# A change to a kernel

A Trainium2 kernel in Tile. Each change is traced through the code before it is run; then its result is given, and at the end why.

## The inputs

From the reference program:

~~~python
D_MODEL = 1024
BATCH = 1
SEQ = 512
DEPTH = 2
N_A_LAYERS = DEPTH // 2
N_B_LAYERS = DEPTH - N_A_LAYERS
LRU_WIDTH = D_MODEL
LRU_BLOCKS = 8
LRU_BLOCK_W = LRU_WIDTH // LRU_BLOCKS
CONV_WIDTH = 4
LRU_C = 8.0
HEAD_DIM = 128
Q_HEADS = D_MODEL // HEAD_DIM
KV_HEADS = 2
Q_PER_KV = Q_HEADS // KV_HEADS
DILATION_GROUPS = ((128, 1), (512, 4), (2048, 16))
N_GROUPS = len(DILATION_GROUPS)
ATT_BLOCK = 128
ROPE_DIM = HEAD_DIM // 4
ROPE_THETA = 500000.0
FFN_HIDDEN = -(-8 * D_MODEL // (3 * 256)) * 256
EPS = 1e-6
NEG_INF = -1e30
kernel_name = "yoco_rglru_dilated_swa_hybrid"
_drawn_inputs = setup_inputs
def setup_inputs(seed: int = 0) -> dict:
    key = jax.random.key(seed)
    ks = jax.random.split(key, 32)
    def nrm(k, shape, fan_in):
        return jax.random.normal(k, shape, jnp.float32) * (fan_in ** -0.5)
    def gain(k, shape):
        return 1.0 + 0.05 * jax.random.normal(k, shape, jnp.float32)
    def bias(k, shape):
        return 0.01 * jax.random.normal(k, shape, jnp.float32)
    nA, nB = N_A_LAYERS, N_B_LAYERS
    a8 = jax.random.uniform(ks[9], (nA, LRU_WIDTH), jnp.float32, 0.9, 0.999)
    a0 = a8 ** (1.0 / LRU_C)
    lam = jnp.log(a0) - jnp.log1p(-a0)
    return {
        "x": jax.random.normal(ks[0], (BATCH, SEQ, D_MODEL), jnp.float32),
        "positions": jnp.broadcast_to(jnp.arange(SEQ, dtype=jnp.int32)[None, :], (BATCH, SEQ)),
        "a_norm": gain(ks[1], (nA, D_MODEL)),
        "a_w_in": nrm(ks[2], (nA, D_MODEL, 2 * LRU_WIDTH), D_MODEL),
        "a_conv_w": nrm(ks[3], (nA, CONV_WIDTH, LRU_WIDTH), CONV_WIDTH),
        "a_conv_b": bias(ks[4], (nA, LRU_WIDTH)),
        "a_gate_a_w": nrm(ks[5], (nA, LRU_BLOCKS, LRU_BLOCK_W, LRU_BLOCK_W), LRU_BLOCK_W),
        "a_gate_a_b": bias(ks[6], (nA, LRU_WIDTH)),
        "a_gate_x_w": nrm(ks[7], (nA, LRU_BLOCKS, LRU_BLOCK_W, LRU_BLOCK_W), LRU_BLOCK_W),
        "a_gate_x_b": bias(ks[8], (nA, LRU_WIDTH)),
        "a_lambda": lam,
        "a_w_out": nrm(ks[10], (nA, LRU_WIDTH, D_MODEL), LRU_WIDTH),
        "a_ffn_norm": gain(ks[11], (nA, D_MODEL)),
        "a_ffn_w_in": nrm(ks[12], (nA, D_MODEL, 2 * FFN_HIDDEN), D_MODEL),
        "a_ffn_w_out": nrm(ks[13], (nA, FFN_HIDDEN, D_MODEL), FFN_HIDDEN),
        "kv_norm": gain(ks[14], (D_MODEL,)),
        "w_kv": nrm(ks[15], (D_MODEL, N_GROUPS * 2 * KV_HEADS * HEAD_DIM), D_MODEL),
        "k_norm": gain(ks[16], (N_GROUPS, HEAD_DIM)),
        "b_norm": gain(ks[17], (nB, D_MODEL)),
        "b_w_q": nrm(ks[18], (nB, D_MODEL, N_GROUPS * Q_HEADS * HEAD_DIM), D_MODEL),
        "b_q_norm": gain(ks[19], (nB, N_GROUPS, HEAD_DIM)),
        "b_w_o": nrm(ks[20], (nB, Q_HEADS * HEAD_DIM, D_MODEL), Q_HEADS * HEAD_DIM),
        "b_ffn_norm": gain(ks[21], (nB, D_MODEL)),
        "b_ffn_w_in": nrm(ks[22], (nB, D_MODEL, 2 * FFN_HIDDEN), D_MODEL),
        "b_ffn_w_out": nrm(ks[23], (nB, FFN_HIDDEN, D_MODEL), FFN_HIDDEN),
    }
def setup_inputs(seed=0):
    import zlib
    import numpy as np
    out = dict(_drawn_inputs(seed))
    spreads = {}
    factors = {'a_gate_a_b': 8.0,
     'a_gate_x_b': 8.0,
     'kv_norm': 6.101,
     'k_norm': 8.0,
     'b_norm': 8.0,
     'b_q_norm': 8.0,
     'b_ffn_norm': 7.789}
    for name, (base, spread) in spreads.items():
        noise = np.random.default_rng([zlib.crc32(name.encode()), seed]).standard_normal(out[name].shape)
        drawn = base * np.exp(spread * noise) if base else spread * noise
        out[name] = __import__('jax').numpy.asarray(drawn.astype(out[name].dtype))
    for name, factor in factors.items():
        out[name] = (out[name] * factor).astype(out[name].dtype)
    return out
~~~

## The kernel

This version passes the check below.

~~~python
import itertools
import math
import numpy as np
import concourse.bass as bass
from concourse import mybir
F32 = mybir.dt.float32
F32R = mybir.dt.float32r
BF16 = mybir.dt.bfloat16
I32 = mybir.dt.int32
AF = mybir.ActivationFunctionType
ALU = mybir.AluOpType
PSUM = bass.MemoryType.PSUM
D = 1024
T = 512
KB = 8
HID = 2816
HB = HID // 128
EPS = 1e-6
NEG = 1e30
MAGIC = 12582912.0
INV_FREQ = [1.0, 0.44036659598350525, 0.1939227432012558, 0.08539710193872452,
            0.03760603070259094, 0.016560440883040428, 0.007292664609849453,
            0.0032114461064338684, 0.0014142135623842478, 0.0006227724370546639,
            0.00027424818836152554, 0.00012076973507646471, 5.3182957344688475e-05,
            2.34199997066753e-05, 1.0313385246263351e-05, 4.541670477919979e-06]
C_AN, C_AF, C_KV, C_BN, C_BF, C_CB, C_GA, C_GX, C_LAM, C_CW = [8 * i for i in range(10)]
N_PAR = C_CW + 32
def _three(v):
    a = round(v * 512.0) / 512.0
    b = round((v - a) * 2097152.0) / 2097152.0
    return a, b, v - a - b
def behind(tc, inst, f):
    tc.add_manual_dep(inst.ins, f.ins.name, mybir.DependencyInfo(
        mybir.DependencyClass.NoSync, mybir.DependencyReason.DATA), reason="order")
class Pool:
    def __init__(self, pool):
        self.pool = pool
    def tile(self, shape, dtype, **k):
        n = shape[-1]
        step = 64 // (2 if dtype == BF16 else 4)
        if math.prod(shape[1:]) % step:
            n = -(-n // step) * step
        return self.pool.tile([*shape[:-1], n], dtype, **k)[..., :shape[-1]]
class Stream:
    def __init__(self, tc, nc, pool, pieces, ahead_load, ahead_split):
        self.tc, self.nc, self.pool, self.pieces = tc, nc, pool, pieces
        self.al, self.asp = ahead_load, ahead_split
        self.raw, self.parts = {}, {}
        self.nl = self.ns = self.cut = 0
        self.hold = {}
    def _load(self, i):
        ap = self.pieces[i][0]
        r = self.pool.tile([128, 1024], F32, name=f"wr{i}", tag="wr", bufs=2)
        w = ap.shape[-1]
        self.raw[i] = (r, w)
        return [lambda c=c, q=q: q.dma_start(r[:, c], ap[:, c]) for c, q in
                itertools.zip_longest(self._cuts(i, w), self.queues if i < self.cut else (), fillvalue=self.nc.sync)]
    def _cuts(self, i, w):
        return [slice(0, 256), slice(256, 512), slice(512, 1024)] if i < self.cut else [slice(0, w)]
    def _split(self, i):
        nc = self.nc
        r, w = self.raw.pop(i)
        hi = self.pool.tile([128, 1024], F32R, name=f"wh{i}", tag="wh")
        lo = self.pool.tile([128, 1024], F32R, name=f"wl{i}", tag="wl")
        self.parts[i] = (hi, lo)
        def do(c):
            with self.tc.high_priority():
                nc.scalar.copy(hi[:, c], r[:, c])
                kind = self.pieces[i][1]
                if kind == "dma":
                    nc.scalar.mul(lo[:, c], r[:, c], -1.0)
                    nc.gpsimd.dma_start(lo[:, c], self.pieces[i][0][:, c], accum_op=ALU.add)
                else:
                    eng = nc.gpsimd if kind == "pool" else nc.vector
                    a = eng.tensor_tensor(lo[:, c], r[:, c], hi[:, c].bitcast(F32), ALU.subtract)
                    if i in self.hold:
                        behind(self.tc, a, self.hold[i])
        return [lambda c=c: do(c) for c in self._cuts(i, w)]
    def start(self, n, *queues):
        self.cut = self.nl = self.ns = n
        self.queues = queues
        loads, splits = zip(*[(self._load(i), self._split(i)) for i in range(n)])
        return [[x[j] for x in y] for y in (loads, splits) for j in range(3)]
    def load_to(self, i):
        while self.nl < min(len(self.pieces), i + 1):
            for step in self._load(self.nl):
                step()
            self.nl += 1
    def prefetch(self, i):
        n = len(self.pieces)
        self.load_to(i + self.al)
        while self.ns < min(n, i + self.asp + 1):
            for step in self._split(self.ns):
                step()
            self.ns += 1
    def get(self, i):
        self.prefetch(i)
        return self.parts.pop(i)
def trunk(tc, A, out):
    nc = tc.nc
    V, S, G, PE = nc.vector, nc.scalar, nc.gpsimd, nc.tensor
    def mm3(ps, w, x, first, last):
        (wh, wl), (xh, xl) = w, x
        PE.matmul(ps, wh, xh, start=first, stop=False)
        PE.matmul(ps, wh, xl, start=False, stop=False)
        PE.matmul(ps, wl, xh, start=False, stop=last)
    pieces = []
    def add_pieces(aps, kind="", but=0):
        start = len(pieces)
        pieces.extend((a, "" if but and i % but == 0 else kind) for i, a in enumerate(aps))
        return start
    lru_order = [8, 9, 10, 11, 12, 13, 14, 15, 0, 1, 2, 3, 4, 5, 6, 7]
    p_in = add_pieces([A["w_in"][m] for m in lru_order[:4]])
    add_pieces([A["w_in"][m] for m in lru_order[4:15]], "dma", 3)
    add_pieces([A["w_in"][m] for m in lru_order[15:]])
    p_aout = add_pieces([A["a_out"][m] for m in range(8)])
    def ffn_pieces(wi, wo):
        a = add_pieces([A[wi][b] for j in range(HB) for b in (j, HB + j)])
        b = add_pieces([A[wo][m][:, c0:c1] for m in range(8) for c0, c1 in ((0, 1024), (1024, 2048), (2048, 2816))])
        return a, b
    p_f1 = ffn_pieces("f1_in", "f1_out")
    p_kv = add_pieces([A["w_kv"][i] for i in range(12)])
    p_q = add_pieces([A["w_q"][i] for i in (*range(24), *range(20, 24))], "dma")
    p_o = add_pieces([A["w_o"][i] for i in range(8)], "dma")
    p_f2 = ffn_pieces("f2_in", "f2_out")
    with tc.tile_pool(name="keep", bufs=1) as kp, tc.tile_pool(name="wts", bufs=3) as wp, \
            tc.tile_pool(name="ps", bufs=1, space=PSUM) as pp:
        kp, wp = Pool(kp), Pool(wp)
        ws = Stream(tc, nc, wp, pieces, 2, 1)
        def bank(tag="mm", name="ps"):
            return pp.tile([128, 512], F32, name=name, tag=tag, bufs={"mm": 4, "PT": 2}.get(tag, 1))
        h = [kp.tile([128, T], F32, name=f"h{k}") for k in range(KB)]
        xh = [kp.tile([128, T], F32R, name=f"xh{k}") for k in range(KB)]
        xl = [kp.tile([128, T], F32R, name=f"xl{k}") for k in range(KB)]
        par = kp.tile([128, 128], F32, name="par")[:, :N_PAR]
        ident = kp.tile([128, 128], F32, name="ident")
        ones = kp.tile([128, 128], F32, name="ones")
        ssum = kp.tile([128, T], F32, name="ssum")
        def run(steps):
            for step in steps:
                step()
        G.memset(ones, 1.0)
        load_a, load_b, load_c, *splits = ws.start(2, nc.scalar)
        nc.sync.dma_start(par, A["par"])
        run(load_a)
        for k in range(KB):
            nc.sync.dma_start(h[k], A["x"][k])
            run({1: load_b, 3: load_c}.get(k, ()))
        G.memset(ident, 0.0)
        G.affine_select(ident, ident, pattern=[[-1, 128]], compare_op=ALU.not_equal, fill=1.0,
                        base=0, channel_multiplier=1)
        def rsqrt(v, pool, tag):
            w = v.shape[-1]
            y = pool.tile([128, w], F32, name=tag + "y", tag=tag + "y")
            a = pool.tile([128, w], F32, name=tag + "a", tag=tag + "a")
            V.tensor_scalar(y.bitcast(I32), v.bitcast(I32), -0.5, float(0x5F3759DF), ALU.mult, ALU.add)
            s = 0.375
            V.tensor_mul(a, y, v)
            V.scalar_tensor_tensor(a, a, -0.5 * s, y, ALU.mult, ALU.mult)
            V.scalar_tensor_tensor(y, a, 1.5 * s, y, ALU.add, ALU.mult)
            V.scalar_tensor_tensor(a, y, -1.0 / (s * s), v, ALU.mult, ALU.mult)
            V.tensor_mul(a, a, y)
            V.scalar_tensor_tensor(a, a, 10.0 / 3.0, a, ALU.add, ALU.mult)
            V.scalar_tensor_tensor(y, a, 5.0, y, ALU.add, ALU.mult)
            return y
        def split(src, gain, hi, lo):
            a = S.activation(hi, src, AF.Copy, scale=gain)
            V.scalar_tensor_tensor(lo, src, gain, hi.bitcast(F32), ALU.mult, ALU.subtract)
            return a
        def halve(src, hi, lo, eng=None):
            S.copy(hi, src)
            (eng or V).tensor_tensor(lo, src, hi.bitcast(F32), ALU.subtract)
        def squares(k, pool, tag="sq", bufs=1):
            if k == 0:
                S.activation(ssum, h[0], AF.Square)
            else:
                sq = pool.tile([128, T], F32, name="sq", tag=tag, bufs=bufs)
                S.activation(sq, h[k], AF.Square)
                return V.tensor_add(ssum, ssum, sq)
        def gain(c, k):
            return par[:, c + k:c + k + 1]
        def mean_squares(pool, views, tag):
            ps = bank("O")
            for j, v in enumerate(views):
                PE.matmul(ps[:, j:j + 1], v, ones[:, 0:1], start=True, stop=True)
            v = pool.tile([128, len(views)], F32, name=tag + "v", tag=tag + "v")
            V.tensor_scalar(v, ps[:, :len(views)], 1.0 / D, EPS, ALU.mult, ALU.add)
            return v, rsqrt(v, pool, tag)
        def norm_factors(pool):
            return mean_squares(pool, [ssum[:, 128 * n:128 * n + 128] for n in range(4)], "nr")[1]
        def norm_rows(pool, r, tag="sq", bufs=1, copy=S.copy, hold=None):
            dg = pool.tile([128, T], F32, name="dg", tag=tag, bufs=bufs)
            ps = bank("O")
            for n in range(4):
                a = V.tensor_scalar(dg[:, 128 * n:128 * n + 128], ident, r[:, n:n + 1], None, ALU.mult)
            if hold:
                ws.hold[hold] = a
            PE.matmul(ps, ones, dg, start=True, stop=True)
            rb = pool.tile([128, T], F32, name="rb", bufs=1)
            copy(rb, ps)
            return rb
        def out_proj(p0, nk, per, act_h, act_l, after):
            i = p0
            for m in range(8):
                ps = bank()
                parts = []
                for k in range(nk):
                    if k % per == 0:
                        parts = ws.get(i)
                        i += 1
                    c = (k % per) * 128
                    mm3(ps, (parts[0][:, c:c + 128], parts[1][:, c:c + 128]), (act_h[k], act_l[k]), k == 0, k == nk - 1)
                V.tensor_add(h[m], h[m], ps)
                after(m)
        with tc.tile_pool(name="lru", bufs=2) as lp, \
                tc.tile_pool(name="few", bufs=2) as ls:
            lp = Pool(lp)
            small = Pool(ls)
            warm = lp.tile([128, T], F32, name="warm", tag="y", bufs=4).bitcast(BF16)[:, :T]
            V.memset(warm, 1.0)
            idle = bank("S")
            for _ in range(9):
                PE.matmul(idle, warm[:, 0:128], warm, start=True, stop=True)
            for k in range(KB):
                with tc.high_priority():
                    a = split(h[k], gain(C_AN, k), xh[k], xl[k])
                    if k:
                        behind(tc, a, before)
                    before = a
                run(splits.pop(0) if k in (0, 1, 3) else ())
            def in_block(i, tag="mm", between=None):
                ps = bank(tag)
                wh, wl = ws.get(i)
                for k in range(KB):
                    c = slice(128 * k, 128 * k + 128)
                    mm3(ps, (wh[:, c], wl[:, c]), (xh[k], xl[k]), k == 0, k == KB - 1)
                    if k == 2 and between:
                        between()
                return ps
            parts = [ws.get(0), ws.get(1)]
            first = [bank(), bank()]
            for k in range(KB):
                c = slice(128 * k, 128 * k + 128)
                for ps, (wh, wl) in zip(first, parts):
                    mm3(ps, (wh[:, c], wl[:, c]), (xh[k], xl[k]), k == 0, k == KB - 1)
            gw = [lp.tile([128, 1024], F32, name=f"gw{i}", bufs=1) for i in range(2)]
            for g in range(2):
                nc.sync.dma_start(gw[g], A["gates"][g])
            with tc.high_priority():
                for k in range(KB):
                    ws.hold[3] = squares(k, lp, "q", 3)
            norm = []
            def soon(fn, *args):
                with tc.high_priority():
                    norm.append(fn(*args))
            first.append(in_block(2, between=lambda: soon(norm_factors, small)))
            first.append(in_block(3, between=lambda: soon(norm_rows, lp, norm[0], "q", 3, V.tensor_copy, 4)))
            rb = norm[1]
            first.append(in_block(4, "PT"))
            lam = par[:, C_LAM:C_LAM + 8]
            sp4, nsp8 = (small.tile([128, 8], F32, name=n, bufs=1) for n in ("sp4", "nsp8"))
            l1 = small.tile([128, 8], F32, name="l1", bufs=1)
            l2 = small.tile([128, 8], F32, name="l2", bufs=1)
            l3 = small.tile([128, 8], F32, name="l3", bufs=1)
            V.scalar_tensor_tensor(l1, lam, -1.0, lam, ALU.mult, ALU.max)
            S.activation(l1, l1, AF.Exp, scale=-1.0)
            V.tensor_scalar(l2, l1, 2.0, None, ALU.add)
            V.reciprocal(l2, l2)
            V.tensor_mul(l1, l1, l2)
            V.tensor_mul(l2, l1, l1)
            V.tensor_scalar(l3, l2, 1.0 / 15.0, 1.0 / 13.0, ALU.mult, ALU.add)
            for c in (11, 9, 7, 5, 3, 1):
                V.tensor_mul(l3, l3, l2)
                V.tensor_scalar(l3, l3, 1.0 / c, None, ALU.add)
            V.tensor_mul(l3, l3, l1)
            V.tensor_scalar(sp4, lam, -1.0, 0.0, ALU.mult, ALU.max)
            V.scalar_tensor_tensor(sp4, l3, 2.0, sp4, ALU.mult, ALU.add)
            V.tensor_scalar(nsp8, sp4, -8.0, None, ALU.mult)
            V.tensor_scalar(sp4, sp4, 4.0, None, ALU.mult)
            def perm(t):
                return t.rearrange("q (n i p) -> q n p i", n=4, i=32, p=4)
            def mine(t):
                return t.rearrange("q (n p i) -> q n p i", n=4, p=4, i=32)
            hgh = [lp.tile([128, T], F32R, name=f"hgh{k}", bufs=1) for k in range(KB)]
            hgl = [lp.tile([128, T], F32R, name=f"hgl{k}", bufs=1) for k in range(KB)]
            gated = [lp.tile([128, T], F32, name=f"gated{k}", bufs=1) for k in range(KB)]
            rate, tau, runs, done = [None] * 4, [None] * 4, [], []
            def act_order(inst):
                for f in runs:
                    behind(tc, inst, f)
            def end_run():
                runs[:], done[:] = done, []
            def x_block(b, ps):
                xp = lp.tile([128, 640], F32, name="xp", bufs=2)[:, :T + 4]
                G.memset(xp[:, 0:3], 0.0)
                V.tensor_tensor(perm(xp[:, 3:3 + T]), mine(ps), mine(rb), ALU.mult)
                xc = lp.tile([128, T], F32, name="xc", bufs=5)
                cw = [par[:, C_CW + 4 * b + j:C_CW + 4 * b + j + 1] for j in range(4)]
                S.activation(xc, xp[:, 0:T], AF.Identity, bias=gain(C_CB, b), scale=cw[0])
                for j in range(1, 4):
                    V.scalar_tensor_tensor(xc, xp[:, j:j + T], cw[j], xc, ALU.mult, ALU.add)
                return b, xc
            def x_gates(b, xc):
                c = slice(128 * b, 128 * b + 128)
                pr, pi = bank("SO"[b % 2]), bank("PT")
                PE.matmul(pr, gw[0][:, c], xc, start=True, stop=True)
                PE.matmul(pi, gw[1][:, c], xc, start=True, stop=True)
                sl = slice(T * (b % 2), T * (b % 2) + T)
                if b % 2 == 0:
                    rate[b // 2] = lp.tile([128, 2 * T], F32, name="rate", bufs=4)
                    tau[b // 2] = lp.tile([128, 2 * T], F32, name="tau", bufs=4)
                r = rate[b // 2][:, sl]
                act_order(S.activation(r, pr, AF.Sigmoid, bias=gain(C_GA, b)))
                ig = lp.tile([128, T], F32, name="ig")
                act_order(S.activation(ig, pi, AF.Sigmoid, bias=gain(C_GX, b)))
                done.append(S.activation(tau[b // 2][:, sl], r, AF.Tanh, scale=sp4[:, b:b + 1]))
                V.tensor_tensor(gated[b], ig, xc, ALU.mult)
            def decays(half):
                end_run()
                for b in range(4 * half, 4 * half + 4):
                    a = rate[b // 2][:, T * (b % 2):T * (b % 2) + T]
                    done.append(S.activation(a, a, AF.Exp, scale=nsp8[:, b:b + 1]))
                    act_order(done[-1])
                end_run()
                for t in tau[2 * half:2 * half + 2]:
                    done.append(S.activation(t, t, AF.Sqrt))
                    act_order(done[-1])
                end_run()
            def recur(b):
                a, t = (x[b // 2][:, T * (b % 2):T * (b % 2) + T] for x in (rate, tau))
                V.scalar_tensor_tensor(gated[b], a, 1.0, gated[b], ALU.add, ALU.mult)
                V.tensor_tensor(gated[b], gated[b], t, ALU.mult)
                V.tensor_tensor_scan(gated[b], a, gated[b], 0.0, ALU.mult, ALU.add)
            def y_block(b, ps):
                y = lp.tile([128, T], F32, name="y", bufs=4)
                V.tensor_tensor(y, ps, rb, ALU.mult)
                return b, y
            def y_gate(b, y):
                z = lp.tile([128, T], F32, name="z", tag="xc", bufs=5)
                act_order(S.activation(perm(z), mine(y), AF.Gelu_apprx_tanh))
                V.tensor_tensor(z, z, gated[b], ALU.mult)
                halve(z, hgh[b], hgl[b])
            xs, ys, decayed, ready = [], [], [], 0
            ws.asp = 2
            for i, m in enumerate(lru_order):
                ps = first.pop(0) if first else in_block(p_in + i)
                if i in (5, 6, 8, 9):
                    for _ in range(2):
                        b, xc = xs.pop(0)
                        x_gates(b, xc)
                    if b % 4 == 3:
                        decays(b // 4)
                        decayed += range(b - 3, b + 1)
                        ready += 1
                if m < 8:
                    ys.append(y_block(m, ps))
                else:
                    xs.append(x_block(m - 8, ps))
                if i not in (6, 9):
                    for b in decayed[:2]:
                        recur(decayed.pop(0))
                while ys and ready == 2 and ys[0][0] < 8 - len(decayed):
                    y_gate(*ys.pop(0))
            ws.asp = 1
            def end_a(m, ps):
                V.tensor_tensor(mine(h[m]), mine(h[m]), perm(ps), ALU.add)
                split(h[m], gain(C_AF, m), xh[m], xl[m])
                squares(m, lp, "q", 3)
            for ms in ((0, 1), *((m,) for m in range(2, 8))):
                parts = [ws.get(p_aout + m) for m in ms]
                first = [bank() for m in ms]
                for k in range(KB):
                    c = slice(128 * k, 128 * k + 128)
                    for ps, (wh, wl) in zip(first, parts):
                        mm3(ps, (wh[:, c], wl[:, c]), (hgh[k], hgl[k]), k == 0, k == KB - 1)
                for m, ps in zip(ms, first):
                    end_a(m, ps)
        def swiglu(fp, p, after):
            gh = [fp.tile([128, T], F32R, name=f"gh{j}", bufs=1) for j in range(HB)]
            gl = [fp.tile([128, T], F32R, name=f"gl{j}", bufs=1) for j in range(HB)]
            for j in range(HB):
                pair = []
                for i in range(2):
                    ps = bank()
                    wh, wl = ws.get(p[0] + 2 * j + i)
                    for k in range(KB):
                        c = slice(128 * k, 128 * k + 128)
                        mm3(ps, (wh[:, c], wl[:, c]), (xh[k], xl[k]), k == 0, k == KB - 1)
                    pair.append(ps)
                    if j == 0 and i == 0:
                        r = norm_factors(fp)
                if j == 0:
                    rb = norm_rows(fp, r)
                g = fp.tile([128, T], F32, name="g")
                u = fp.tile([128, T], F32, name="u")
                V.tensor_tensor(g, pair[0], rb, ALU.mult)
                S.activation(g, g, AF.Silu)
                V.tensor_tensor(u, pair[1], rb, ALU.mult)
                G.tensor_tensor(u, u, g, ALU.mult)
                halve(u, gh[j], gl[j])
            out_proj(p[1], HB, 8, gh, gl, after)
        with tc.tile_pool(name="tables", bufs=1) as rp:
            rp = Pool(rp)
            with tc.tile_pool(name="ffn1", bufs=2) as fp:
                fp = Pool(fp)
                tables = []
                def after_f1(m):
                    split(h[m], gain(C_KV, m), xh[m], xl[m])
                    squares(m, fp)
                    if m == 0:
                        tables.extend(rotary(tc, A, rp, fp))
                swiglu(fp, p_f1, after_f1)
            with tc.tile_pool(name="att", bufs=2) as ap:
                ap = Pool(ap)
                attention(tc, A, ap, ws, dict(locals()))
        with tc.tile_pool(name="ffn2", bufs=2) as fp:
            fp = Pool(fp)
            def after_f2(m):
                nc.sync.dma_start(out[m], h[m])
            swiglu(fp, p_f2, after_f2)
N_KN = 4
STATS = 5
N_PR = 4
LAG_T, LAG_V = 3, 4
START_Q = 11
def rotary(tc, A, rp, tp):
    nc = tc.nc
    V, S = nc.vector, nc.scalar
    rp.tile([128, 16], F32, name="pad")
    far = rp.tile([128, 4, 160], BF16, name="far", bufs=1)
    S.dma_start(far, A["far"])
    grow = rp.tile([128, 6, 128], F32, name="grow", bufs=1)
    S.dma_start(grow, A["row_gains"])
    V.tensor_scalar(grow[:, 3:6], grow[:, 3:6], -(128.0 ** -0.5), None, ALU.mult)
    pos = rp.tile([128, 8], I32, name="pos", bufs=1)
    S.dma_start(pos, A["pos"])
    inv = rp.tile([128, 16], F32, name="inv", bufs=1)
    S.dma_start(inv, A["inv_freq"])
    posf = rp.tile([128, 8], F32, name="posf", bufs=1)
    V.tensor_copy(posf, pos)
    cc = rp.tile([128, 8, 16], F32, name="cc", bufs=1)
    ss = rp.tile([128, 8, 2, 16], F32, name="ss", bufs=1)
    tmp = [tp.tile([128, 512], F32, name="rtmp") for _ in range(2)]
    ang, a1, a0, s1, k2, t = (tmp[i % 2][:, 128 * (i // 2):128 * (i // 2) + 128] for i in range(6))
    V.tensor_tensor(ang.rearrange("q (c f) -> q c f", f=16), posf.unsqueeze(2).to_broadcast([128, 8, 16]),
                    inv.unsqueeze(1).to_broadcast([128, 8, 16]), ALU.mult)
    two_pi = 2.0 * math.pi
    def rounded(dst, src, f):
        V.tensor_scalar(dst, src, f, MAGIC, ALU.mult, ALU.add)
        V.tensor_scalar(dst, dst, -MAGIC, None, ALU.add)
    def fma(dst, x, c, y):
        V.scalar_tensor_tensor(dst, x, c, y, ALU.mult, ALU.add)
    m0 = _three(math.remainder(2.0 ** 14, two_pi))
    m1 = _three(math.remainder(2.0 ** 23, two_pi))
    c3 = _three(two_pi)
    rounded(a0, ang, 2.0 ** -14)
    fma(s1, a0, -(2.0 ** 14), ang)
    rounded(a1, a0, 2.0 ** -9)
    fma(a0, a1, -512.0, a0)
    fma(s1, a0, m0[0], s1)
    fma(s1, a1, m1[0], s1)
    rounded(k2, s1, 1.0 / two_pi)
    fma(s1, k2, -c3[0], s1)
    fma(s1, a0, m0[1], s1)
    fma(s1, a1, m1[1], s1)
    fma(s1, k2, -c3[1], s1)
    rounded(t, s1, 1.0 / two_pi)
    fma(s1, t, -c3[0], s1)
    fma(s1, t, -c3[1], s1)
    V.tensor_add(k2, k2, t)
    fma(s1, a0, m0[2], s1)
    fma(s1, a1, m1[2], s1)
    fma(s1, k2, -c3[2], s1)
    V.scalar_tensor_tensor(t, s1, -1.0, s1, ALU.mult, ALU.max)
    V.tensor_scalar(t, t, -0.5, math.pi / 2.0, ALU.mult, ALU.add)
    S.activation(s1, s1, AF.Sin, scale=0.5)
    S.activation(t, t, AF.Sin)
    V.tensor_mul(a0, s1, t)
    V.tensor_mul(a1, s1, s1)
    for c in range(2):
        V.tensor_scalar(ss[:, :, c, :], a0.rearrange("q (c f) -> q c f", f=16), 4.0 * c - 2.0, None, ALU.mult)
    V.tensor_scalar(cc, a1.rearrange("q (c f) -> q c f", f=16), -2.0, 1.0, ALU.mult, ALU.add)
    return far, grow, cc, ss
def attention(tc, A, ap, ws, env):
    nc = tc.nc
    V, S, G, PE = nc.vector, nc.scalar, nc.gpsimd, nc.tensor
    h, xh, xl, ident, ssum = env["h"], env["xh"], env["xl"], env["ident"], env["ssum"]
    bank, mm3, split, halve, rsqrt = env["bank"], env["mm3"], env["split"], env["halve"], env["rsqrt"]
    gain, p_kv, p_q, p_o = env["gain"], env["p_kv"], env["p_q"], env["p_o"]
    far, grow, cc, ss = env["tables"]
    ap.tile([128, 112], F32, name="pad", bufs=1)
    def by_phase(t):
        return t.rearrange("q (n p i) -> q p n i", n=4, p=4)
    def phases(t):
        return t.rearrange("q (p n i) -> q p n i", n=4, p=4)
    sph = ap.tile([128, T], F32, name="sph", tag="kn", bufs=N_KN)
    G.tensor_copy(phases(sph), by_phase(ssum))
    views = [t[:, 128 * j:128 * j + 128] for t in (ssum, sph) for j in range(4)]
    epsv = ap.tile([128, 8], F32, name="epsv", bufs=1)
    rstd = []
    def stats():
        msq, r = env["mean_squares"](ap, views, "ms")
        rstd.append(r)
        V.tensor_scalar(epsv, msq, EPS, None, ALU.mult)
        S.dma_start(near, A["near"])
    near = ssum.bitcast(BF16).rearrange("q (p k) -> q p k", p=4)
    def collect(raw, nh, j, n, st, tab, g_row):
        if j == 0:
            st["sq"] = ap.tile([128, n * nh], F32, name="sqc", tag=f"sqc{nh}").rearrange("q (t i) -> q t i", i=nh)
            st["kn"] = []
        dst = ap.tile([128, 512], F32, name="kn", tag="kn", bufs=N_KN)
        rows = raw[:, :128 * nh]
        x = dst.rearrange("q (h d) -> q h d", d=128)[:, :nh]
        V.tensor_tensor(x, rows.rearrange("q (h d) -> q h d", d=128),
                        grow[:, g_row].unsqueeze(1).to_broadcast([128, nh, 128]), ALU.mult)
        S.activation(rows, rows, AF.Square)
        V.tensor_reduce(st["sq"][:, j], rows.rearrange("q (i d) -> q i d", i=nh), mybir.AxisListType.X, ALU.add)
        st["kn"].append(dst)
        at(1, lambda: rotate(x, nh, tab))
    def rotate(x, nh, tab):
        a = ap.tile([128, 4, 32], F32, name="ra", tag="ra")[:, :nh]
        b = ap.tile([128, 4, 32], F32, name="rbt", tag="rbt", bufs=1)[:, :nh]
        cct = cc[:, tab].unsqueeze(1).unsqueeze(1).to_broadcast([128, nh, 2, 16])
        sst = [ss[:, tab, c, :].unsqueeze(1).to_broadcast([128, nh, 16]) for c in range(2)]
        V.tensor_tensor(*(v.rearrange("q h (c f) -> q h c f", c=2) for v in (a, x[:, :, 0:32])), cct, ALU.mult)
        V.tensor_tensor(b[:, :, 0:16], x[:, :, 16:32], sst[0], ALU.mult)
        V.tensor_tensor(b[:, :, 16:32], x[:, :, 0:16], sst[1], ALU.mult)
        V.tensor_tensor(x[:, :, 0:32], a, b, ALU.add)
    def normed(st, nh, tab, turn, lag, tiles=range(4)):
        kn = dict(zip(tiles, st["kn"]))
        first, n = tiles[0], len(tiles)
        def factors():
            sq = st["sq"]
            V.scalar_tensor_tensor(sq, sq, 1.0 / 128.0,
                                   epsv[:, tab + first:tab + first + n].unsqueeze(2).to_broadcast([128, n, nh]),
                                   ALU.mult, ALU.add)
            st["r"] = rsqrt(sq.rearrange("q t i -> q (t i)"), ap, f"qr{nh}")
        def scale(t):
            j = nh * (t - first)
            x = kn[t].rearrange("q (h d) -> q h d", d=128)[:, :nh]
            V.tensor_tensor(x, x, st["r"][:, j:j + nh].unsqueeze(2).to_broadcast([128, nh, 128]), ALU.mult)
        at(1, factors)
        for j, t in enumerate(tiles):
            at(2 + j, lambda t=t: scale(t))
            at(lag + j, lambda t=t: turn(t, kn[t]))
    later, now = [], [0]
    def at(steps, fn):
        later.append((now[0] + steps, len(later), fn))
        later.sort(key=lambda e: e[:2])
    def tick():
        now[0] += 1
        while later and later[0][0] <= now[0]:
            later.pop(0)[2]()
    free = itertools.chain(["mm", "mm", "mm", "mm", "S", "O"] * 4, itertools.repeat("mm"))
    def project(p0, xh, xl, done, tiles=range(4)):
        ps = [None] * 4
        for kk in range(4):
            wh, wl = ws.get(p0 + kk)
            for t in tiles:
                r = slice(128 * t, 128 * t + 128)
                if kk == 0:
                    ps[t] = bank(next(free))
                for k2 in range(2):
                    k = 2 * kk + k2
                    c = slice(512 * k2, 512 * k2 + 512)
                    PE.matmul(ps[t], xh[k][:, r], wh[:, c], start=k == 0, stop=False)
                    PE.matmul(ps[t], xh[k][:, r], wl[:, c], start=False, stop=False)
                    PE.matmul(ps[t], xl[k][:, r], wh[:, c], start=False, stop=k == 7)
                if kk == 3:
                    done(t, ps[t])
                tick()
                yield
    kh, kl = ([[ap.tile([128, 512], F32R, name=f"{n}{g}{a}", bufs=1) for g in range(3)] for a in range(2)]
              for n in ("kh", "kl"))
    vh, vl = ([ap.tile([128, 3, 512], F32R, name=f"{n}{a}", bufs=1) for a in range(2)] for n in ("vh", "vl"))
    v2h, v2l = (ap.tile([128, 2, 512], F32R, name=n, tag=n, bufs=1) for n in ("ph", "pl"))
    xph, xpl = [], []
    for k in range(KB):
        tags = (("qt", 12), ("qt", 12)) if k < 6 else (("qh", 3), ("ql", 3))
        for lst, src, (tag, bufs), eng in ((xph, xh, tags[0], S.copy), (xpl, xl, tags[1], G.tensor_copy)):
            lst.append(ap.tile([128, T], F32R, name="xp", tag=tag, bufs=bufs))
            eng(phases(lst[k]), by_phase(src[k].bitcast(F32)))
    at(STATS, stats)
    ws.asp = 2
    for g in range(3):
        def done_kv(t, ps, g=g, st={}):
            tab = 0 if g == 0 else 4
            c = slice(128 * t, 128 * t + 128)
            vv = ps[:, 256:512].rearrange("q (a d) -> q a d", a=2)
            collect(ps, 2, t, 4, st, tab + t, g)
            ro = rstd[0][:, tab + t:tab + t + 1]
            lo_half, hi_half = slice(0, 64), slice(64, 128)
            if g < 2:
                rows = [(0, slice(0, 128))] if g == 0 else [(1, lo_half), (2, hi_half)]
                parts = [(vv[r, a], ro[r], vh[a][r, i, c], vl[a][r, i, c]) for i, r in rows for a in range(2)]
            else:
                cs = slice(256 * (t % 2), 256 * (t % 2) + 256)
                parts = [[vv, ro] + [x[:, t // 2, cs].rearrange("q (a d) -> q a d", a=2) for x in (v2h, v2l)]]
            for v, r, hi, lo in parts:
                S.activation(hi, v, AF.Copy, scale=r)
                V.scalar_tensor_tensor(lo, v, r, hi.bitcast(F32), ALU.mult, ALU.subtract)
            if g == 2 and t % 2 == 1:
                def shift(i=t // 2):
                    cs = slice(256 * i, 256 * i + 256)
                    for src, dst in ((v2h, vh), (v2l, vl)):
                        for b, r, w in ((1, lo_half, hi_half), (2, hi_half, lo_half)):
                            for a in range(2):
                                nc.gpsimd.dma_start(dst[a][w, b, cs].bitcast(F32).rearrange("q (p d) -> q p d", p=2),
                                              src[r, i].bitcast(F32).rearrange("q (p a d) -> q a p d", p=2, a=2)[:, a])
                at(2, shift)
            if t == 3:
                def turn(j, rows):
                    c = slice(128 * j, 128 * j + 128)
                    pt = bank("PT")
                    for i in range(2):
                        PE.transpose(pt[:, 128 * i:128 * i + 128], rows[:, 128 * i:128 * i + 128], ident)
                    for a in range(2):
                        halve(pt[:, 128 * a:128 * a + 128], kh[a][g][:, c], kl[a][g][:, c])
                normed(st, 2, tab, turn, 10)
        for _ in project(p_kv + 4 * g, *((xh, xl) if g == 0 else (xph, xpl)), done_kv):
            pass
    for k in range(KB):
        split(h[k], gain(C_BN, k), xh[k], xl[k])
    qt = {}
    def project_q(kv):
        for g in range(3):
            for j, tiles in enumerate((range(2), range(2, 4)) if kv and g == 2 else (range(4),)):
                def done_q(t, ps, g=g, st={}, tiles=tiles):
                    collect(ps, 4, t - tiles[0], len(tiles), st, t, 3 + g)
                    if t == tiles[-1]:
                        def turn(j, rows):
                            pt = bank("PT")
                            for i in range(4):
                                PE.transpose(pt[:, 128 * i:128 * i + 128], rows[:, 128 * i:128 * i + 128], ident)
                            q = ap.tile([128, 4, 4, 32], F32, name="qt", bufs=12)
                            S.copy(q, pt.rearrange("q (h p i) -> q p h i", h=4, p=4))
                            qt[j, kv, g] = q
                            if not kv and not j:
                                query_part(0, 0, g)
                        normed(st, 4, 0, turn, 8 if len(tiles) > 2 else 5, tiles)
                yield from project(p_q + 12 * kv + 4 * g + 4 * j, xh, xl, done_q, tiles)
    def first(fn):
        def run(*args):
            with tc.high_priority():
                return fn(*args)
        return run
    o_t = ap.tile([128, 4, 384], F32, name="o_t", bufs=1)
    qs_, prs, phs, pos_, filling = {}, {}, {}, {}, [True]
    def query_part(kv, n, g):
        if kv and n % 2:
            tags = (f"kh{g}0", f"kl{g}0", 1)
        else:
            tags = ("qh", "ql", 3)
        qh, ql = [ap.tile([128, 512], F32R, name=x, tag=x, bufs=tags[2]) for x in tags[:2]]
        halve(qt.pop((n, kv, g)).rearrange("q p h i -> q (p h i)"), qh, ql)
        qs_[kv, n, g] = qh, ql
    def query_parts(kv, n):
        for g in range(3):
            if (kv, n, g) not in qs_:
                query_part(kv, n, g)
    def scores(kv, n, p):
        if p == 0:
            query_parts(kv, n)
        q = [qs_[kv, n, g] for g in range(3)]
        nb = 1 if n < 2 else 2
        w = 64 * nb
        g0 = 128 if n == 0 else 256
        width = g0 + 2 * w
        qs = slice(128 * p, 128 * p + 128)
        ps = bank("S" if filling[0] or p % 2 else "mm")
        keys = [(0, slice(128 * (n + 1) - g0, 128 * (n + 1)))] + [(g, slice(128 * p, 128 * p + w)) for g in (1, 2)]
        fars = ps[:, g0:width]
        outs = [ps[:, :g0]]
        if nb == 1:
            outs += [fars[:, 0:64], fars[:, 64:128]]
        else:
            outs += [fars.rearrange("q (b k) -> q b k", k=64)[:, 0:4:3], fars[:, 64:192]]
        for (g, ks), o in zip(keys, outs):
            mm3(o, (q[g][0][:, qs], q[g][1][:, qs]), (kh[kv][g][:, ks], kl[kv][g][:, ks]), True, True)
        pr = ap.tile([128, 512], F32, name="pr", tag="pr", bufs=N_PR)
        mn = ap.tile([128, 2], F32, name="mn", bufs=4)
        softmax(n, p, ps, pr, mn, g0, w, nb)
        prs[kv, n, p] = pr
        if n < 3 and p == (2 if kv else 3) or not kv and p == 3 and (0, 1, 2) in qt:
            query_parts(kv + n // 3, (n + 1) % 4)
    @first
    def softmax(n, p, ps, pr, mn, g0, w, nb):
        width = g0 + 2 * w
        V.tensor_tensor_reduce(pr[:, :g0], ps[:, :g0], near[:, p, 256 - g0:256], 1.0, 3e38,
                               ALU.add, ALU.min, mn[:, 0:1])
        f0 = 96 - 32 * n if n < 2 else 32 * (3 - n)
        V.tensor_tensor_reduce(
            pr[:, g0:width].rearrange("q (a k) -> q a k", k=64),
            ps[:, g0:width].rearrange("q (a k) -> q a k", k=64),
            far[:, 0:2 * nb, f0:f0 + 64], 1.0, mn[:, 0:1], ALU.add, ALU.min, mn[:, 1:2])
        den = ap.tile([128, 1], F32, name="den", bufs=4)
        S.activation(pr[:, :width], pr[:, :width], AF.Exp, bias=mn[:, 1:2], scale=-1.0, accum_out=den)
        V.reciprocal(den, den)
        G.tensor_scalar(pr[:, :width], pr[:, :width], den, None, ALU.mult)
    def blocks(n, p):
        nb = 1 if n == 0 else 2
        return [(0, n - nb + 1 + j) for j in range(nb)] + [(g, p) for g in ((1,) if n < 2 else (1, 2))]
    def turned(kv, n, p):
        pr = prs.pop((kv, n, p))
        pt = bank("PT")
        nb = len(blocks(n, p))
        for j in range(nb):
            c = slice(128 * j, 128 * j + 128)
            PE.transpose(pt[:, c], pr[:, c], ident)
        if p % 2 == 0:
            tags = ("vh0", "vl0") if kv and p else ("ph", "pl")
            phs[kv, n, p // 2] = [ap.tile([128, 4, 2, 128], F32R, name=x, tag=x, bufs=1) for x in tags]
        ph, pl = phs[kv, n, p // 2]
        first(halve)(pt.rearrange("q (b k) -> q b k", k=128)[:, :nb], ph[:, :nb, p % 2], pl[:, :nb, p % 2])
    def values(kv, n, p):
        if p % 2 == 0:
            return
        if p == 1:
            pos_[0] = bank("mm" if kv else "O")
        po = pos_[0]
        ph, pl = phs.pop((kv, n, p // 2))
        bl = blocks(n, p)
        for j, (g, vt) in enumerate(bl):
            for i in range(1 if g == 0 else 2):
                if g:
                    vt, x, c0, cw = p - 1 + i, (ph[:, j, i], pl[:, j, i]), 128 * (p - 1 + i), 128
                else:
                    x, c0, cw = (ph[:, j], pl[:, j]), 128 * (p - 1), 256
                vs = slice(128 * vt, 128 * vt + 128)
                mm3(po[:, c0:c0 + cw], (vh[kv][:, g, vs], vl[kv][:, g, vs]), x, j == 0,
                    j == len(bl) - 1 and i == 1)
        if p < 3:
            return
        src = po.rearrange("q (p h i) -> q h p i", p=4, h=4)
        ns = slice(128 * n, 128 * n + 128)
        if kv == 0 and n < 3:
            S.copy(o_t[:, :, ns].rearrange("q h (p i) -> q h p i", p=4), src)
        else:
            for i in range(4):
                halve(src[:, i], xh[4 * kv + i][:, ns].rearrange("q (p i) -> q p i", p=4),
                      xl[4 * kv + i][:, ns].rearrange("q (p i) -> q p i", p=4))
    def attend():
        units = [(kv, n, p) for kv in range(2) for n in range(4) for p in range(4)]
        for u in range(32 + LAG_V):
            for lag, stage in ((LAG_V, values), (LAG_T, turned), (0, scores)):
                if 0 <= u - lag < 32 and (stage is not values or (u - lag) % 2):
                    stage(*units[u - lag])
                    yield u
    def out_half(kv, after):
        for m in range(8):
            if m % 2 == 0:
                wh, wl = ws.get(p_o + 4 * kv + m // 2)
            ps = bank()
            for k in range(4):
                c = slice(512 * (m % 2) + 128 * k, 512 * (m % 2) + 128 * k + 128)
                mm3(ps, (wh[:, c], wl[:, c]), (xh[4 * kv + k], xl[4 * kv + k]), k == 0, k == 3)
                if k % 2 == 1:
                    if k == 3:
                        V.tensor_add(h[m], h[m], ps)
                        after(m)
                    tick()
                    yield
    def drain(*its):
        for it in its:
            for _ in it:
                pass
    def move():
        for i in range(4):
            halve(o_t[:, i, :], xh[i][:, 0:384], xl[i][:, 0:384])
    drain(project_q(0))
    q1, o0 = project_q(1), out_half(0, lambda m: None)
    drain(itertools.islice(q1, START_Q))
    plan = [(q1, 40 - START_Q, 0, 12), (q1, 4, 12, 15), (q1, 4, 15, 18.5), (o0, 16, 20, 37)]
    given, stage = [0] * len(plan), {}
    for k, u in enumerate(attend()):
        stage[u] = stage.get(u, 0) + 1
        at_u = u + 0.4 * stage[u]
        for i, (fill, steps, u0, u1) in enumerate(plan):
            if u < u0:
                continue
            due = steps if u >= u1 else min(steps, int(steps * (at_u - u0) / (u1 - u0)))
            while given[i] < due:
                next(fill, None)
                given[i] += 1
                if i == 1 and given[i] == steps:
                    move()
                if i == 2 and given[i] == steps:
                    filling[0] = False
        if k % 2:
            tick()
    drain(o0)
    ws.asp = 1
    for _ in out_half(1, lambda m: env["squares"](m, ap, "qh", 3)):
        pass
    for m in range(8):
        split(h[m], gain(C_BF, m), xh[m], xl[m])
def _layout(a):
    f = {k: np.asarray(v) for k, v in a.items()}
    def blocks(w):
        k, n = w.shape
        return w.reshape(k // 128, 128, n // 128, 128).transpose(2, 1, 0, 3).reshape(n // 128, 128, k)
    def cols(v):
        return v.reshape(8, 128).T
    r = {}
    x = f["x"][0].T.reshape(1024, 4, 32, 4).transpose(0, 1, 3, 2)
    r["x"] = x.reshape(8, 128, 512)
    conv = f["a_conv_w"][0].reshape(4, 8, 128).transpose(2, 1, 0).reshape(128, 32)
    r["par"] = np.concatenate([cols(f[n].reshape(-1)) for n in (
        "a_norm", "a_ffn_norm", "kv_norm", "b_norm", "b_ffn_norm", "a_conv_b", "a_gate_a_b", "a_gate_x_b",
        "a_lambda")] + [conv], axis=1)
    r["w_in"] = blocks(f["a_w_in"][0])
    r["gates"] = np.stack([f[n][0].transpose(1, 0, 2).reshape(128, 1024) for n in ("a_gate_a_w", "a_gate_x_w")])
    r["a_out"] = blocks(f["a_w_out"][0])
    r["f1_in"] = blocks(f["a_ffn_w_in"][0])
    r["f1_out"] = blocks(f["a_ffn_w_out"][0])
    r["w_kv"] = f["w_kv"].reshape(4, 2, 128, 3, 512).transpose(3, 0, 2, 1, 4).reshape(12, 128, 1024)
    r["w_q"] = f["b_w_q"][0].reshape(4, 2, 128, 3, 2, 512).transpose(4, 3, 0, 2, 1, 5).reshape(24, 128, 1024)
    r["w_o"] = f["b_w_o"][0].reshape(2, 4, 128, 4, 2, 128).transpose(0, 3, 2, 4, 1, 5).reshape(8, 128, 1024)
    r["f2_in"] = blocks(f["b_ffn_w_in"][0])
    r["f2_out"] = blocks(f["b_ffn_w_out"][0])
    gains = np.concatenate([f["k_norm"], f["b_q_norm"][0]], axis=0)
    r["row_gains"] = np.broadcast_to(gains[None], (128, 6, 128))
    t = np.arange(512).reshape(4, 32, 4).transpose(0, 2, 1)
    order = np.concatenate([t.reshape(4, 128).T, t.transpose(1, 0, 2).reshape(4, 128).T], axis=1)
    r["pos"] = f["positions"][0][order]
    r["inv_freq"] = np.broadcast_to(np.array(INV_FREQ, np.float32)[None], (128, 16))
    r["near"], r["far"] = _masks()
    return {k: np.ascontiguousarray(v) for k, v in r.items()}
def _masks():
    import ml_dtypes
    i = np.arange(32)[:, None]
    off = (4 * np.arange(32)[None, :] + np.arange(4)[:, None]).reshape(1, 128)
    n, j = np.repeat(np.arange(4), 32)[None], np.tile(np.arange(32), 4)[None]
    near = np.stack([np.concatenate([off >= 4 * i + p, off <= 4 * i + p], axis=1) for p in range(4)], axis=1)
    causal = (n < 3) | (j <= i)
    far = np.stack([causal, causal & ((i - j) % 4 == 0)], axis=1)
    none = np.zeros((32, 2, 96), bool)
    far = np.concatenate([far, none[:, :, :32], far[:, ::-1, 64:], none], axis=2).reshape(32, 2, 2, 160)
    far = far.transpose(0, 2, 1, 3).reshape(32, 4, 160)
    return [np.tile(np.where(ok, 0.0, NEG).astype(ml_dtypes.bfloat16), (4, 1, 1)) for ok in (near, far)]
def kernel(**inputs):
    import concourse.bacc as _bacc
    import concourse.tile as _tile
    from concourse.bass_utils import run_bass_kernel_spmd as _run
    arrays = _layout(inputs)
    nc = _bacc.Bacc("TRN2", target_bir_lowering=False, num_devices=1)
    args = {k: nc.dram_tensor(f"in_{k}", v.shape, mybir.dt.from_np(v.dtype), kind="ExternalInput").ap()
            for k, v in arrays.items()}
    out = nc.dram_tensor("out_h", (8, 128, 512), F32, kind="ExternalOutput").ap()
    with _tile.TileContext(nc) as tc:
        trunk(tc, args, out)
    r = _run(nc, [{f"in_{k}": v for k, v in arrays.items()}], core_ids=[0])
    o = np.asarray(r.results[0]["out_h"]).reshape(1024, 4, 4, 32).transpose(0, 1, 3, 2).reshape(1024, 512)
    return np.ascontiguousarray(o.T).reshape(1, 512, 1024)
~~~

## The check

Each version is built for the chip and then run in the instruction-level simulator with its race detector on. The run must end, and the outputs must be finite and agree with the reference within bounds. A version can fail by a data race, a semaphore race, a deadlock, NaN or inf, wrong values, a read of memory that it has not written, or a refusal by the build. The simulator fills memory that was never written with NaN and refuses most reads of bytes that still belong to an earlier tile. Tile gives a tile its slot at its first write; tiles of one tag take their slots in the order in which the code first writes them, while other ready work may be reordered; a deadlock over slots is found when the kernel is built.

## Change 1, to the kernel above

~~~diff
--- before.py
+++ after.py
@@ -130,8 +130,8 @@
         def bank(tag="mm", name="ps"):
             return pp.tile([128, 512], F32, name=name, tag=tag, bufs={"mm": 4, "PT": 2}.get(tag, 1))
         h = [kp.tile([128, T], F32, name=f"h{k}") for k in range(KB)]
-        xh = [kp.tile([128, T], F32R, name=f"xh{k}") for k in range(KB)]
-        xl = [kp.tile([128, T], F32R, name=f"xl{k}") for k in range(KB)]
+        xhs, xls = (kp.tile([128, KB * T], F32R, name=n).rearrange("q (k t) -> q k t", k=KB) for n in ("xh", "xl"))
+        xh, xl = ([x[:, k] for k in range(KB)] for x in (xhs, xls))
         par = kp.tile([128, 128], F32, name="par")[:, :N_PAR]
         ident = kp.tile([128, 128], F32, name="ident")
         ones = kp.tile([128, 128], F32, name="ones")
@@ -234,7 +234,7 @@
                 for k in range(KB):
                     c = slice(128 * k, 128 * k + 128)
                     mm3(ps, (wh[:, c], wl[:, c]), (xh[k], xl[k]), k == 0, k == KB - 1)
-                    if k == 2 and between:
+                    if k == 5 and between:
                         between()
                 return ps
             parts = [ws.get(0), ws.get(1)]
@@ -421,7 +421,7 @@
 N_KN = 4
 STATS = 5
 N_PR = 4
-LAG_T, LAG_V = 3, 4
+LAG = 3
 START_Q = 11
 def rotary(tc, A, rp, tp):
     nc = tc.nc
@@ -736,16 +736,19 @@
         if kv == 0 and n < 3:
             S.copy(o_t[:, :, ns].rearrange("q h (p i) -> q h p i", p=4), src)
         else:
-            for i in range(4):
-                halve(src[:, i], xh[4 * kv + i][:, ns].rearrange("q (p i) -> q p i", p=4),
-                      xl[4 * kv + i][:, ns].rearrange("q (p i) -> q p i", p=4))
+            halve(src, *(x[:, 4 * kv:4 * kv + 4, ns].rearrange("q h (p i) -> q h p i", p=4)
+                         for x in (env["xhs"], env["xls"])))
     def attend():
         units = [(kv, n, p) for kv in range(2) for n in range(4) for p in range(4)]
-        for u in range(32 + LAG_V):
-            for lag, stage in ((LAG_V, values), (LAG_T, turned), (0, scores)):
-                if 0 <= u - lag < 32 and (stage is not values or (u - lag) % 2):
-                    stage(*units[u - lag])
-                    yield u
+        for u in range(32 + LAG):
+            if u >= LAG:
+                turned(*units[u - LAG])
+            yield u + 0.4
+            if u < 32:
+                scores(*units[u])
+            yield u + 1.0
+            if u >= LAG and (u - LAG) % 2:
+                values(*units[u - LAG])
     def out_half(kv, after):
         for m in range(8):
             if m % 2 == 0:
@@ -771,14 +774,12 @@
     q1, o0 = project_q(1), out_half(0, lambda m: None)
     drain(itertools.islice(q1, START_Q))
     plan = [(q1, 40 - START_Q, 0, 12), (q1, 4, 12, 15), (q1, 4, 15, 18.5), (o0, 16, 20, 37)]
-    given, stage = [0] * len(plan), {}
+    given = [0] * len(plan)
     for k, u in enumerate(attend()):
-        stage[u] = stage.get(u, 0) + 1
-        at_u = u + 0.4 * stage[u]
         for i, (fill, steps, u0, u1) in enumerate(plan):
-            if u < u0:
+            if u <= u0:
                 continue
-            due = steps if u >= u1 else min(steps, int(steps * (at_u - u0) / (u1 - u0)))
+            due = steps if u >= u1 else int(steps * (u - u0) / (u1 - u0))
             while given[i] < due:
                 next(fill, None)
                 given[i] += 1
~~~

### Trace

1. The hunks, in order.
 - `xhs, xls`: two `keep` tiles [128, 4096] F32R viewed as [128, 8, 512]; `xh`, `xl` become lists of slices.
 - `between` fires at `k == 5` instead of `k == 2` in `in_block`; this touches PSUM tag "O" and tag "q".
 - `LAG_T, LAG_V = 3, 4` becomes `LAG = 3`.
 - The last part of `values` uses one 4-D `halve` on `xhs`/`xls` instead of four.
 - `attend` is reordered, with yields of `u + 0.4` and `u + 1.0`.
 - The filling loop drops `stage`/`at_u` and compares the yielded `u` with `plan`.

2. Merged tiles. Sixteen tiles of 2048 bytes become two of 16384 bytes, the same 32 KiB. In `Pool.tile`, 4096 % 16 is 0, so there is no padding. The names "xh" and "xl" are distinct tags of `keep`. `x[:, k]` is a [128, 512] view with unit step, as the matmuls and `split` expect. Do `xhs`, `xls` reach `attention`? They are locals of `trunk`, and `dict(locals())` is taken there after their definition, so `env["xhs"]` resolves. Every element is written through `xh[k]` by `split` before its first matmul. Nothing fails here.

3. `between` at k = 5. In `in_block(2)`, `norm_factors` now follows 18 matmuls instead of 9; it reads `ssum`, which depends on `h` and ScalarE/VectorE work only, not on this block's result. In `in_block(3)`, `norm_rows` reads `norm[0]`, appended in the previous block. `rb = norm[1]` is read after block 3 returns. The "mm" tag holds four banks: first[0], first[1], block 2, block 3; block 4 takes "PT". "O" has one slot, used by `norm_factors`, then by `norm_rows`, whose diagonal depends on the first. No cycle arises. `hold[4]` is assigned after `ws.get(3)` has already split piece 4 (ns < 5), at either k, so it has no effect on the order. Closed.

4. The 4-D `halve`. `src` is po as "q h p i", shape [128, 4, 4, 32]; the destination `x[:, 4*kv:4*kv+4, ns]` is [128, 4, 128], rearranged to [128, 4, 4, 32]. The shapes match. The ScalarE copy of the same `src` shape into `o_t` is in the neighbouring branch. The VectorE subtract has one PSUM input (`src`) and one SBUF input, within the Trainium skill's PSUM page, which allows at most one tensor input from PSUM. Three free dimensions also occur in `rotate`. The partitions come from dim 0 only. Closed.

5. `attend` by hand. Old order at u: values(u-4), turned(u-3), scores(u). New at u: turned(u-3), yield u+0.4, scores(u), yield u+1.0, values(u-3) if u-3 is odd.
 - u = 0: yield 0.4, scores(0), yield 1.0.
 - u = 4: turned(1), 4.4, scores(4), 5.0, values(1).
 - u = 34: turned(31), 34.4, 35.0, values(31), reached when the generator resumes.
 The mutual order of the three stages is unchanged: values(1) still precedes turned(2). `phs` and the single "ph"/"pl" slots are popped by values(1) before turned(2) allocates again. What changed is the position of the fills: the fill of yield u+1.0 now runs before values(u-3).

6. Question: does any fill depend on a `values` of the same trip? Three plan events have data or state behind them: `move()`, `filling[0] = False`, and `o0`.
 - `move()` fires when plan 1, `(q1, 4, 12, 15)`, reaches 4. Due at 12.4: int(4*0.4/3) = 0; 13.0: 1; 13.4: 1; 14.0: 2; 14.4: int(3.2) = 3; 15.0: `u >= u1`, so 4. It fires at the yield of 15.0.
 - That yield comes from loop trip u = 14: 14 + 1.0. At that moment turned(11) and scores(14) are emitted, and the generator is suspended just before `if u >= LAG and (u - LAG) % 2: values(...)`.
 - 14 - 3 = 11, odd, so values(11) comes next, after `move()`.

7. What values(11) writes. Unit 11 is (kv 0, n 2, p 3). With `p == 3`, `kv == 0 and n < 3`, it executes `S.copy(o_t[:, :, ns]...)` with ns = 256:384. `move()` does `halve(o_t[:, i, :], xh[i][:, 0:384], xl[i][:, 0:384])` for i in 0..3, so it reads columns 0:384 of `o_t`. Columns 0:128 come from unit 3 (end of u = 6), 128:256 from unit 7 (end of u = 10). Columns 256:384 have no writer before the read in code order.
 Does another write cover them? `o_t` is written only by that copy in `values`, for n = 0, 1, 2; n = 3 goes to `xhs`. Nothing clears it.

8. Could dependency tracking put the read later? It orders by program order: the copy of values(11) is emitted after the read, so Tile makes it a write after read and the copy waits for the halves. The priorities do not reverse that. In the older schedule values(11) ran as the first stage of u = 15, before any yield with u >= 15, so `move()` followed it; that boundary is now crossed.

9. What the bytes hold. `o_t` has one slot in the "att" pool, opened after the "lru" and "ffn1" pools closed; both used that part of SBUF (`gh`/`gl` alone are 44 tiles of 2 KiB). So the 512 bytes per partition of each head are most likely left from an earlier tile, otherwise never written. In either case the read is of bytes `o_t` never wrote.

10. Remaining places. `o0` starts past 20: 20.4 gives 0, 21.0 gives 0, 21.4 gives 1. values(15), writing columns 384:512 of xh 0..3, runs after yield 19.0, so it precedes. `filling` turns at 19.0 (`u >= 18.5`); the remaining q1 steps read xh[4..7], whose first overwrite is values(19) at the end of u = 22. Both hold.

11. Weighing. The tile merge, the 4-D halve and the later `between` hold. The fault is certain on every schedule: `move()` at 15.0 reads `o_t[:, :, 256:384]` ahead of its only writer. The forecast is a read of bytes that were never written for this tile; NaN would be the second form of it.

Verdict before the run: it reads memory that it has not written, or goes out of bounds (chance of passing: 4 in 100).

### Result

The version read memory that it had not written, or went out of bounds.

~~~text
RuntimeError: Attempt to read data for sbuf tensor o_t_4435 (id: 630) accessed memory that's potentially conflicting with
  - tau_719 (line 43, 
~~~

## Trying a fix

Steps 6 and 7 found this: `move()` at yield 15.0 precedes `values(11)`. The refused read is of `o_t_4435` (id 630), over bytes of the earlier tile `tau_719`, line 43; the message is cut there. The repair must complete the second `q1` plan after that `values`, at 15.4.

~~~diff
--- before.py
+++ after.py
@@ -774,5 +774,5 @@
     q1, o0 = project_q(1), out_half(0, lambda m: None)
     drain(itertools.islice(q1, START_Q))
-    plan = [(q1, 40 - START_Q, 0, 12), (q1, 4, 12, 15), (q1, 4, 15, 18.5), (o0, 16, 20, 37)]
+    plan = [(q1, 40 - START_Q, 0, 12), (q1, 4, 12, 15.2), (q1, 4, 15, 18.5), (o0, 16, 20, 37)]
     given = [0] * len(plan)
     for k, u in enumerate(attend()):
~~~

At 15.0 the plan now gives int(4*3/3.2) = 3; the fourth step and `move()` come at 15.4, after `values(11)`. The next `q1` plan gives 0 at 15.4 and 1 at 16.0, so the four steps reading `xh[0..3]` still precede `move()`, and `values(15)` follows it. No tile is added. The remaining risk is a second fault in the merged tiles or in bank order, hidden by this early stop. Chance of passing: 90 in 100.

The patched version passed the check.

The run confirms that firing `move()` at 15.4 clears the refusal; the patched version was not run on a chip. The patch cures the fault and gives up only one yield of earliness for that fourth step and `move()`. The "at 15.4" in "The repair must complete the second `q1` plan after that `values`, at 15.4" is too strong: by the code, emitting `values(*units[u - LAG])` before the yield of `u + 1.0` would also put the writer first, with `move()` still at 15.0.

## Why change 1 failed

The deciding rule is that a read needs its writer ahead of it in code order; that change 1 breaks it comes from the code, and the refusal comes from the message. Before the change the yield after `scores(14)` had `at_u` 14.8, due int(3.73) = 3, and `values` of unit 11 opened trip 15 ahead of its first yield. By the code a chip is harmed too: stale columns go into `xh` and `xl`, which `out_half(0)` multiplies.

The trace in hindsight. The forecast was right, by the real cause; steps 6 and 7 decided it.

Step 5 is false in "the fill of yield u+1.0 now runs before values(u-3)", given as what changed. The old loop also yielded after `scores(u)` and before `values(u-3)`, which opened the next trip. What changed at that yield is the number that the plan is compared with, 15.0 in place of 14.8 (yielded 14). The yield between `values` and the next `turned` is also gone; in trip 15 it was where `move()` used to fire.

Step 9 left open whether the bytes were an earlier tile's or never written; the message settles it with a tile of the "lru" pool.

The patched version passed, so the check found no second fault behind this one.

To carry over. When a generator's stages or yielded values are changed and a schedule table compares those values with thresholds, recompute at which yield each threshold fires and check that every writer of what the triggered step reads has already been emitted.
